# A starting credit of one on six compute semaphores of the dense and MoE loops, with their wait thresholds raised to match

A Trainium2 kernel in raw Bass, reviewed for correctness before it was run.

## The reference

~~~python
import jax, jax.numpy as jnp
from jax import lax
import numpy as np
D_MODEL = 1024
BATCH = 1
SEQ = 256
DEPTH = 2
CHUNK = 64
N_META = 16
POOL_WINDOWS = (2, 4, 8, 16)
N_POOL_GROUPS = len(POOL_WINDOWS)
POOL_GROUP = D_MODEL // N_POOL_GROUPS
CONV_WIDTH = 3
D_FF = 7 * D_MODEL // 2
N_EXPERTS = 8
TOP_K = 2
EPS = 1e-6
N_POOL_LAYERS = (DEPTH + 1) // 2
N_CONV_LAYERS = DEPTH // 2
kernel_name = "hybrid_pool_shortconv_moe_encoder"
def rms_norm(x, g):
    xf = x.astype(jnp.float32)
    y = xf * lax.rsqrt(jnp.mean(xf * xf, axis=-1, keepdims=True) + EPS)
    return (y * g.astype(jnp.float32)).astype(x.dtype)
def pool_mixer(h, w_grp, scale):
    T = h.shape[1]
    hf = h.astype(jnp.float32)
    cs = jnp.cumsum(hf, axis=1)
    pos = jnp.arange(1, T + 1, dtype=jnp.float32)[:, None]
    outs = []
    for g, w in enumerate(POOL_WINDOWS):
        sl = slice(g * POOL_GROUP, (g + 1) * POOL_GROUP)
        c = cs[..., sl]
        lower = jnp.pad(c, ((0, 0), (w, 0), (0, 0)))[:, :T]
        mean = (c - lower) / jnp.minimum(pos, float(w))
        d = (mean - hf[..., sl]).astype(h.dtype)
        outs.append(jnp.einsum('btc,cd->btd', d, w_grp[g]))
    return jnp.concatenate(outs, axis=-1) * scale
def conv_mixer(h, w_in, conv_k, w_out):
    bcv = jnp.einsum('btd,de->bte', h, w_in)
    b, c, v = jnp.split(bcv, 3, axis=-1)
    u = c * v
    y = lax.conv_general_dilated(
        u, conv_k[:, None, :], window_strides=(1,), padding=[(CONV_WIDTH - 1, 0)],
        dimension_numbers=('NWC', 'WIO', 'NWC'), feature_group_count=u.shape[-1])
    return jnp.einsum('btd,de->bte', b * y, w_out)
def swiglu(h, w_gate, w_up, w_down):
    a = jnp.einsum('btd,df->btf', h, w_gate)
    u = jnp.einsum('btd,df->btf', h, w_up)
    return jnp.einsum('btf,fd->btd', jax.nn.silu(a) * u, w_down)
def moe_swiglu(h, router, w_gate, w_up, w_down):
    logits = jnp.einsum('btd,de->bte', h, router).astype(jnp.float32)
    top_v, top_i = lax.top_k(logits, TOP_K)
    top_w = jax.nn.softmax(top_v, axis=-1)
    gates = jnp.sum(jax.nn.one_hot(top_i, N_EXPERTS, dtype=jnp.float32) * top_w[..., None], axis=-2)
    gates = gates.astype(h.dtype)
    out = jnp.zeros_like(h)
    for e in range(N_EXPERTS):
        out = out + gates[..., e:e + 1] * swiglu(h, w_gate[e], w_up[e], w_down[e])
    return out
def setup_inputs(seed: int = 0) -> dict:
    key = jax.random.key(seed)
    ks = jax.random.split(key, 20)
    D, F, E, G, Dg = D_MODEL, D_FF, N_EXPERTS, N_POOL_GROUPS, POOL_GROUP
    Lp, Lc = N_POOL_LAYERS, N_CONV_LAYERS
    nrm = lambda k, s, sc: jax.random.normal(k, s, jnp.float32) * sc
    gain = lambda k, s: 1.0 + 0.05 * jax.random.normal(k, s, jnp.float32)
    return {
        "x": nrm(ks[0], (BATCH, SEQ, D), 1.0),
        "meta_tokens": nrm(ks[1], (N_META, D), 1.0),
        "pool_norm": gain(ks[2], (Lp, D)),
        "pool_w": nrm(ks[3], (Lp, G, Dg, Dg), Dg ** -0.5),
        "pool_scale": gain(ks[4], (Lp, D)),
        "dense_norm": gain(ks[5], (Lp, D)),
        "dense_w_gate": nrm(ks[6], (Lp, D, F), D ** -0.5),
        "dense_w_up": nrm(ks[7], (Lp, D, F), D ** -0.5),
        "dense_w_down": nrm(ks[8], (Lp, F, D), F ** -0.5),
        "conv_norm": gain(ks[9], (Lc, D)),
        "conv_w_in": nrm(ks[10], (Lc, D, 3 * D), D ** -0.5),
        "conv_kernel": nrm(ks[11], (Lc, CONV_WIDTH, D), CONV_WIDTH ** -0.5),
        "conv_w_out": nrm(ks[12], (Lc, D, D), D ** -0.5),
        "moe_norm": gain(ks[13], (Lc, D)),
        "moe_router": nrm(ks[14], (Lc, D, E), D ** -0.5),
        "moe_w_gate": nrm(ks[15], (Lc, E, D, F), D ** -0.5),
        "moe_w_up": nrm(ks[16], (Lc, E, D, F), D ** -0.5),
        "moe_w_down": nrm(ks[17], (Lc, E, F, D), F ** -0.5),
        "final_norm": gain(ks[18], (D,)),
    }
def reference(x, meta_tokens, pool_norm, pool_w, pool_scale, dense_norm, dense_w_gate, dense_w_up,
              dense_w_down, conv_norm, conv_w_in, conv_kernel, conv_w_out, moe_norm, moe_router,
              moe_w_gate, moe_w_up, moe_w_down, final_norm):
    B = x.shape[0]
    meta = jnp.broadcast_to(meta_tokens[None].astype(x.dtype), (B, N_META, x.shape[-1]))
    h = jnp.concatenate([meta, x], axis=1)
    for i in range(DEPTH):
        j = i // 2
        if i % 2 == 0:
            h = h + pool_mixer(rms_norm(h, pool_norm[j]), pool_w[j], pool_scale[j])
            h = h + swiglu(rms_norm(h, dense_norm[j]), dense_w_gate[j], dense_w_up[j], dense_w_down[j])
        else:
            h = h + conv_mixer(rms_norm(h, conv_norm[j]), conv_w_in[j], conv_kernel[j], conv_w_out[j])
            h = h + moe_swiglu(rms_norm(h, moe_norm[j]), moe_router[j], moe_w_gate[j], moe_w_up[j],
                               moe_w_down[j])
    out = rms_norm(h, final_norm)
    return out[:, N_META:]
_drawn_inputs = setup_inputs
def setup_inputs(seed=0):
    import zlib
    import numpy as np
    out = dict(_drawn_inputs(seed))
    spreads = {}
    factors = {}
    for name, (base, spread) in spreads.items():
        noise = np.random.default_rng([zlib.crc32(name.encode()), seed]).standard_normal(out[name].shape)
        drawn = base * np.exp(spread * noise) if base else spread * noise
        out[name] = __import__('jax').numpy.asarray(drawn.astype(out[name].dtype))
    for name, factor in factors.items():
        out[name] = (out[name] * factor).astype(out[name].dtype)
    return out
~~~

## The kernel before

This version passed the check below.

Parts that the change does not touch are left out, as marked.

~~~python
from contextlib import ExitStack
import concourse.bass as bass
from concourse import mybir
ACT = mybir.ActivationFunctionType
ALU = mybir.AluOpType
AX_X = mybir.AxisListType.X
F32 = mybir.dt.float32
F32R = mybir.dt.float32r
I32 = mybir.dt.int32
U32 = mybir.dt.uint32
P = 128
def build_encoder(nc, x, meta_tokens, pool_norm, pool_w, pool_scale, dense_norm, dense_w_gate,
                  dense_w_up, dense_w_down, conv_norm, conv_w_in, conv_kernel, conv_w_out,
                  moe_norm, moe_router, moe_w_gate, moe_w_up, moe_w_down, final_norm, out):
    SEQ, D = x.shape[1], x.shape[2]
    N_META = meta_tokens.shape[0]
    T = SEQ + N_META
    F = dense_w_gate.shape[2]
    E = moe_router.shape[2]
    TAPS = conv_kernel.shape[1]
    GROUPS, GW = pool_w.shape[1], pool_w.shape[2]
    WINDOWS = (2, 4, 8, 16)
    EPS = 1e-6
    KD = D // P
    KF = F // P
    NS = SEQ + TAPS - 1
    OLD = T - NS
    TT = SEQ // P
    STEPS = F // 512
    assert (KD, TT, GW, GROUPS, E, KF, STEPS, TAPS) == (8, 2, 256, 4, 8, 28, 7, 3)
    RING = 7
    GRAN, SUB = 2048, 1024
    G_GU = 1
    G_DN = G_GU + 2 * KF // 2
    G_CI = G_DN + KF // 2
    G_CO = G_CI + 3 * D // 256
    G_MOE = G_CO + D // 256
    PASS_G = 6 * STEPS
    PASS_S = 2 * PASS_G
    Q_MOE = 2 * G_MOE
    LEAD = 4
    assert PASS_G % RING == 0 and (4 * KF // 4) % RING == 0
    with ExitStack() as ctx:
        def sem(name):
            return ctx.enter_context(nc.semaphore(name))
# ... lines 46 to 53 left out
        A_RAW, A_HI, A_LO = region(RING * GRAN * 4), region(RING * SUB * 4), region(RING * SUB * 4)
        A_AH, A_AL = region(KF * NS * 4), region(KF * NS * 4)
        A_NH, A_NL = region(KD * NS * 4), region(KD * NS * 4)
        A_XN, A_X = region(KD * T * 4), region(KD * T * 4)
# ... lines 58 to 60 left out
        X = place("X", A_X, [P, KD, T], F32)
# ... lines 62 to 110 left out
        ps = ctx.enter_context(nc.psum_tensor("ps", [P, 8, 512], F32))
        PN, PS, DN, CN, MN, CK = 0, KD, 2 * KD, 3 * KD, 4 * KD, 5 * KD
# ... lines 113 to 120 left out
        dn_ready, co_ready = sem("dn_ready"), sem("co_ready")
        dsilu, dmul, dhid_hi, dhid_lo = sem("dsilu"), sem("dmul"), sem("dhid_hi"), sem("dhid_lo")
        c_copied, u_made, z_made, z_hi_done, z_lo_done = (
            sem("c_copied"), sem("u_made"), sem("z_made"), sem("z_hi_done"), sem("z_lo_done"))
# ... lines 125 to 129 left out
        t_ready, y_zero, gath_ready, comb_ready, pt_ready = (
            sem("t_ready"), sem("y_zero"), sem("gath_ready"),
            sem("comb_ready"), sem("pt_ready"))
        silu_done, mul_done, mTh_done, mTl_done, yh_done, yl_done = (
            sem("silu_done"), sem("mul_done"), sem("mTh_done"), sem("mTl_done"), sem("yh_done"), sem("yl_done"))
        xgh_done, xgl_done, pT_done, gs_done, pick_done, comb_added = (
            sem("xgh_done"), sem("xgl_done"), sem("pT_done"), sem("gs_done"), sem("pick_done"), sem("comb_added"))
        ss_fin, rt_fin, o_done = sem("ss_fin"), sem("rt_fin"), sem("o_done")
        def raw_slot(g):
            return g % RING
        def up_step(s):
            return 0 if s == 0 else 12 * s - 4
        def up_end(s):
            return up_step(s) + 7
        def turn_after(s):
            return 12 * s + 11 if s < STEPS - 1 else PASS_S - 5
        block = ctx.enter_context(nc.Block())
        @block.sync
        def _(sp):
# ... lines 149 to 166 left out
            for n in range(STEPS):
                gate_up(G_GU + 2 * n, 0, slice(256 * n, 256 * n + 256))
            with sp.Fori(1, 2) as it:
                for n in range(STEPS):
                    gate_up(G_GU + 2 * n + 2 * RING, (it - 1) * 2,
                            bass.ds(256 * STEPS * it + 256 * n, 256))
            for n in range(2 * STEPS):
                half, i = divmod(n, STEPS)
                load(G_DN + n, 0, dense_w_down[0, 512 * i:512 * i + 512, 512 * half:512 * half + 512]
                     .rearrange("(k p) f -> p k f", p=P), "p (k f) -> p k f", k=4)
            for n in range(3 * KD // 2):
# ... lines 178 to 212 left out
                sp.wait_ge(o_done, tt + 1)
                sp.dma_start(out[0, tt * P:(tt + 1) * P, :], racc[:, tt, :]).then_inc(out_done, 16)
            sp.wait_ge(out_done, 16 * TT)
        @block.gpsimd
        def _(pool):
            pool.memset(ones[:, :], 1.0).then_inc(consts, 1)
            pool.memset(ident[:, :], 0.0).then_inc(consts, 1)
            pool.memset(eps, EPS).then_inc(consts, 1)
            pool.memset(hp[:, 0:1], 0.0).then_inc(consts, 1)
            pool.iota(iota[:, :], pattern=[[1, P]], base=0, channel_multiplier=0,
                      allow_small_or_imprecise_dtypes=True).then_inc(consts, 1)
            pool.memset(slot_of[:, :, :], -1.0).then_inc(consts, 1)
            pool.wait_ge(consts, 6)
            pool.affine_select(out=ident[:, :], in_=ident[:, :], compare_op=ALU.not_equal, fill=1.0,
                               base=0, pattern=[[-1, P]], channel_multiplier=1).then_inc(consts, 1)
            pool.affine_select(out=before[:, :], in_=ones[:, :], compare_op=ALU.is_gt, fill=0.0,
                               base=0, pattern=[[1, P]], channel_multiplier=-1).then_inc(consts, 1)
            pool.wait_ge(sub_done, Q_MOE)
            pool.memset(y_hi[:, :].bitcast(F32), 0.0).then_inc(arena_zero, 1)
            pool.memset(y_lo[:, :].bitcast(F32), 0.0).then_inc(arena_zero, 1)
            pool.memset(pickT[:, :, :].bitcast(F32), 0.0).then_inc(arena_zero, 1)
            pool.memset(slot_gate, 0.0).then_inc(arena_zero, 1)
        @block.scalar
        def _(act):
            prm_src = [(pool_norm, 1), (pool_scale, 1), (dense_norm, 1), (conv_norm, 1), (moe_norm, 1)]
            row = 0
            for src, _ in prm_src:
                act.dma_start(param_rows[row:row + KD, :], src[0].rearrange("(c p) -> c p", p=P)).then_inc(prm_in, 16)
                row += KD
            act.dma_start(param_rows[row:row + TAPS * KD, :],
                          conv_kernel[0].rearrange("t (c p) -> (t c) p", p=P)).then_inc(prm_in, 16)
            act.dma_start(r32[:, :, :], moe_router[0].rearrange("(k p) e -> p k e", p=P)).then_inc(rout_in, 16)
            def hi(q, turns=0):
                if q % 2 == 0:
                    g = q // 2
                    act.wait_ge(raw_full[raw_slot(g)], 16 * (g // RING + 1) + 16 * turns)
                if q >= RING:
                    act.wait_ge(sub_done, q - RING + 1 + 2 * RING * turns)
                nc.scalar.activation(w_hi[:, q % RING, :],
                                     raw[:, raw_slot(q // 2), (q % 2) * SUB:(q % 2 + 1) * SUB],
                                     ACT.Copy).then_inc(hi_done, 1)
            def squares(nn, col, n, chunks=range(KD)):
                for c in chunks:
                    act.wait_ge(x_new, KD * (nn - 1) + c + 1)
                    nc.scalar.activation(xn[:, c * T:c * T + n], X[:, c, col:col + n], ACT.Square).then_inc(sq_done, 1)
            def root(nn, bank, n):
                act.wait_ge(ss_ready, nn + 1)
                nc.scalar.activation(ps[:, bank, 0:n], ps[:, bank, 0:n], ACT.Sqrt, bias=eps,
                                     scale=1.0 / D).then_inc(rt_done, 1)
# ... lines 262 to 271 left out
                                 ACT.Copy).then_inc(x_act, 1)
            act.wait_ge(x_act, 3)
            act.wait_ge(x_dve, 3)
            for c in range(KD):
                nc.scalar.activation(xn[:, c * T:(c + 1) * T], X[:, c, :], ACT.Square).then_inc(sq_done, 1)
            act.wait_ge(consts, 8)
            root(0, 7, T)
            hi(0)
            hi(1)
            norm_hi(0, NS)
            for q in range(2, 2 + LEAD):
                hi(q)
            squares(1, OLD, NS)
            root(1, 4, NS)
            norm_hi(1, NS)
            sg = xn[:, 0:2 * 2 * NS].rearrange("p (b m t) -> p b m t", b=2, m=2)
            hf = xn[:, 2 * 2 * NS:4 * 2 * NS].rearrange("p (b m t) -> p b m t", b=2, m=2)
            act.wait_ge(nl_done, 2 * KD)
            with act.Fori(0, 2) as it:
                for n in range(STEPS):
                    q = 2 * G_GU + 4 * n + LEAD
                    hi(q, 2 * it)
                    hi(q + 1, 2 * it)
                    act.wait_ge(sub_done, 2 * G_GU + 4 * (STEPS * it + n) + 2)
                    act.wait_ge(dmul, STEPS * it + (n - 1 if n >= 2 else 0))
                    b = n % 2
                    nc.scalar.activation(sg[:, b], ps[:, 4 * b:4 * b + 2, 0:NS], ACT.Silu).then_inc(dsilu, 1)
                    hi(q + 2, 2 * it)
                    hi(q + 3, 2 * it)
                    act.wait_ge(dmul, STEPS * it + n + 1)
                    nc.scalar.activation(hid_hi[:, bass.ds(2 * STEPS * it + 2 * n, 2), :], hf[:, b], ACT.Copy).then_inc(dhid_hi, 1)
            q = 2 * G_DN + LEAD
            for _ in range(2 * STEPS):
                hi(q)
                q += 1
            squares(2, OLD, NS, range(4))
            for _ in range(2 * STEPS):
                hi(q)
                q += 1
            squares(2, OLD, NS, range(4, KD))
            root(2, 7, NS)
            norm_hi(2, NS)
            cs = xn[:, 0:2 * NS].rearrange("p (m t) -> p m t", m=2)
            zf = xn[:, 6 * NS:6 * NS + 2 * SEQ].rearrange("p (m t) -> p m t", m=2)
            act.wait_ge(nl_done, 3 * KD)
            for j in range(KD // 2):
                hi(q)
                hi(q + 1)
                act.wait_ge(sub_done, 2 * G_CI + 6 * j + 2)
                if j:
                    act.wait_ge(u_made, j)
                nc.scalar.activation(cs, ps[:, 0:2, 0:NS], ACT.Copy).then_inc(c_copied, 1)
                for i in range(2, 6):
                    hi(q + i)
# ... lines 326 to 330 left out
                q += 1
            act.wait_ge(rout_in, 16)
            nc.scalar.activation(r_hi[:, :, :], r32[:, :, :], ACT.Copy).then_inc(rh_done, 1)
            squares(3, N_META, SEQ)
            root(3, 6, SEQ)
            norm_hi(3, SEQ)
            act.wait_ge(nl_done, 4 * KD)
            for i in range(2 * TT):
                act.wait_ge(rT_ready, i + 1)
                nc.scalar.activation(racc[:, i // 2, 512 * (i % 2):512 * (i % 2) + 512], ps[:, i, :],
                                     ACT.Copy).then_inc(racc_done, 1)
            act.wait_ge(dlog, 1)
            nc.scalar.activation(gw[:, 1, :], gw[:, 0, :], ACT.Exp).then_inc(elog, 1)
            for i in range(2 * TT):
                act.wait_ge(hnT_ready, i + 1)
                nc.scalar.activation(hn_hi[:, i // 2, 512 * (i % 2):512 * (i % 2) + 512],
                                     ps[:, (4, 5, 7, 0)[i], :], ACT.Copy).then_inc(hn_hi_done, 1)
            act.wait_ge(hnT_ready, 4 * TT)
            act.dma_start(gfin[:, :], final_norm.rearrange("(a d) -> a d", a=1).to_broadcast([P, D])).then_inc(gfin_in, 16)
            def gathered(t):
                act.wait_ge(gath_ready, t + 1)
                nc.scalar.activation(xg_hi[:, :, :], ps[:, 6:8, :], ACT.Copy).then_inc(xgh_done, 1)
            def y_high(t):
                act.wait_ge(sub_done, Q_MOE + PASS_S * t)
                act.wait_ge(gs_done, t)
                nc.scalar.activation(y_hi[:, :], ps[:, 4:6, :], ACT.Copy, scale=slot_gate).then_inc(yh_done, 1)
            act.wait_ge(arena_zero, 4)
            act.wait_ge(y_zero, 1)
            gathered(0)
            act.wait_ge(route_done, 1)
            n_pass = act.value_load(npass[0:1, 0:1], min_val=E, max_val=2 * E)
            with act.Fori(0, n_pass) as t:
                turns = t * (PASS_S // (2 * RING))
                for r in range(PASS_S):
                    if r == 3:
                        y_high(t)
                    for s in range(STEPS):
                        if r == up_step(s) + 7:
                            act.wait_ge(sub_done, Q_MOE + PASS_S * t + up_step(s) + 4)
                            act.wait_ge(mul_done, STEPS * t + s)
                            nc.scalar.activation(silu_m[:, :], ps[:, 0, :], ACT.Silu).then_inc(silu_done, 1)
                        if r == turn_after(s) + 3:
                            act.wait_ge(t_ready, STEPS * t + s + 1)
                            nc.scalar.activation(mT_hi[:, :, :], ps[:, 2, :], ACT.Copy).then_inc(mTh_done, 1)
                    if r == up_end(2) + 4:
                        act.wait_ge(pt_ready, t + 1)
                        nc.scalar.activation(pickT[:, :, :], ps[:, 3, 0:TT * P], ACT.Copy).then_inc(pT_done, 1)
                    if r == PASS_S - 1:
                        gathered(t + 1)
                    hi(Q_MOE + r, turns)
            y_high(n_pass)
            act.wait_ge(comb_added, TT * n_pass + TT)
            for tt in range(TT):
                nc.scalar.activation(junk[:, :], racc[:, tt, :], ACT.Square, accum_out=ssum[:, tt:tt + 1]).then_inc(ss_fin, 1)
                act.wait_ge(ss_fin, tt + 1)
            nc.scalar.activation(rstd, ssum, ACT.Sqrt, bias=eps, scale=1.0 / D).then_inc(rt_fin, 1)
        @block.vector
        def _(dve):
            steps = [0]
            def link(ins):
                steps[0] += 1
                ins.then_inc(dve_step, 1)
                dve.wait_ge(dve_step, steps[0])
            def lo(q, turns=0):
                dve.wait_ge(hi_done, q + 1 + 2 * RING * turns)
                nc.vector.tensor_tensor(w_lo[:, q % RING, :],
                                        raw[:, raw_slot(q // 2), (q % 2) * SUB:(q % 2 + 1) * SUB],
                                        w_hi[:, q % RING, :].bitcast(F32), ALU.subtract).then_inc(lo_done, 1)
            def norm_lo(nn, c, n):
                dve.wait_ge(nh_done, KD * nn + c + 1)
                nc.vector.tensor_tensor(n_lo[:, c, 0:n], xn[:, c * T:c * T + n], n_hi[:, c, 0:n].bitcast(F32),
                                        ALU.subtract).then_inc(nl_done, 1)
            def norm(nn, bank, col, n, gain):
                dve.wait_ge(rt_done, nn + 1)
                link(nc.vector.reciprocal(ps[:, bank, 0:n], ps[:, bank, 0:n]))
                for c in range(KD):
                    nc.vector.scalar_tensor_tensor(out=xn[:, c * T:c * T + n], in0=X[:, c, col:col + n],
                                                   scalar=prm[:, gain + c:gain + c + 1], in1=ps[:, bank, 0:n],
                                                   op0=ALU.mult, op1=ALU.mult).then_inc(xn_done, 1)
                    if c:
                        norm_lo(nn, c - 1, n)
                norm_lo(nn, KD - 1, n)
            dve.wait_ge(xT_ready, 1)
# ... lines 414 to 423 left out
            for c in range(KD):
# ... lines 425 to 431 left out
                while reach < w:
                    first += reach
                    link(nc.vector.tensor_tensor(dst[:, first:1 + T], src[:, first:1 + T],
                                                 src[:, first - reach:1 + T - reach], ALU.add))
                    src, dst = dst, (sb if dst is sa else sa)
                    reach *= 2
                o = xn[:, c * T:c * T + NS]
# ... lines 439 to 445 left out
                                                         op0=ALU.mult, op1=ALU.subtract)
                ins.then_inc(xn_done, 1)
                if c:
                    norm_lo(0, c - 1, NS)
            norm_lo(0, KD - 1, NS)
            for q in range(2, 2 + LEAD):
                lo(q)
            for c in range(KD):
                dve.wait_ge(sub_done, c // 4 + 1)
                nc.vector.scalar_tensor_tensor(out=X[:, c, OLD:T], in0=ps[:, c, 0:NS],
                                               scalar=prm[:, PS + c:PS + c + 1], in1=X[:, c, OLD:T],
                                               op0=ALU.mult, op1=ALU.add).then_inc(x_new, 1)
            norm(1, 4, OLD, NS, DN)
            sg = xn[:, 0:2 * 2 * NS].rearrange("p (b m t) -> p b m t", b=2, m=2)
            hf = xn[:, 2 * 2 * NS:4 * 2 * NS].rearrange("p (b m t) -> p b m t", b=2, m=2)
            with dve.Fori(0, 2) as it:
                for n in range(STEPS):
                    q = 2 * G_GU + 4 * n + LEAD
                    lo(q, 2 * it)
                    lo(q + 1, 2 * it)
                    lo(q + 2, 2 * it)
                    b = n % 2
                    dve.wait_ge(dsilu, STEPS * it + n + 1)
                    dve.wait_ge(sub_done, 2 * G_GU + 4 * (STEPS * it + n) + 4)
                    dve.wait_ge(dhid_lo, STEPS * it + (n - 1 if n >= 2 else 0))
                    nc.vector.tensor_tensor(hf[:, b], sg[:, b], ps[:, 4 * b + 2:4 * b + 4, 0:NS],
                                            ALU.mult).then_inc(dmul, 1)
                    lo(q + 3, 2 * it)
                    dve.wait_ge(dhid_hi, STEPS * it + n + 1)
                    at_ = bass.ds(2 * STEPS * it + 2 * n, 2)
                    nc.vector.tensor_tensor(hid_lo[:, at_, :], hf[:, b], hid_hi[:, at_, :].bitcast(F32),
                                            ALU.subtract).then_inc(dhid_lo, 1)
            q = 2 * G_DN + LEAD
            for half in range(2):
                for _ in range(2 * STEPS):
                    lo(q)
                    q += 1
                for c in range(4 * half, 4 * half + 4):
                    if c % 4 < 3:
                        dve.wait_ge(dn_ready, 3 * half + c % 4 + 1)
                    else:
                        dve.wait_ge(sub_done, 2 * G_DN + 2 * STEPS * (half + 1))
                    nc.vector.tensor_tensor(X[:, c, OLD:T], ps[:, (c + 4) % 8, 0:NS], X[:, c, OLD:T], ALU.add).then_inc(x_new, 1)
            norm(2, 7, OLD, NS, CN)
            cs = xn[:, 0:2 * NS].rearrange("p (m t) -> p m t", m=2)
            u = xn[:, 2 * NS:4 * NS].rearrange("p (m t) -> p m t", m=2)
            y = xn[:, 4 * NS:4 * NS + 2 * SEQ].rearrange("p (m t) -> p m t", m=2)
            zf = xn[:, 6 * NS:6 * NS + 2 * SEQ].rearrange("p (m t) -> p m t", m=2)
            for j in range(KD // 2):
# ... lines 495 to 505 left out
                for m in range(2):
                    for k in range(TAPS):
                        tap = prm[:, CK + KD * k + 2 * j + m:CK + KD * k + 2 * j + m + 1]
                        if k == 0:
                            link(nc.vector.tensor_scalar(y[:, m], u[:, m, 0:SEQ], tap, None, ALU.mult))
                        else:
                            link(nc.vector.scalar_tensor_tensor(out=y[:, m], in0=u[:, m, k:k + SEQ], scalar=tap,
                                                                in1=y[:, m], op0=ALU.mult, op1=ALU.add))
# ... lines 514 to 528 left out
            for c in range(KD):
                if c % 2 == 0:
                    dve.wait_ge(co_ready, c // 2 + 1)
                else:
                    dve.wait_ge(sub_done, 2 * G_CO + c + 1)
                nc.vector.tensor_tensor(X[:, c, N_META:T], ps[:, (c + 6) % 8, 0:SEQ], X[:, c, N_META:T],
# ... lines 535 to 579 left out
                nc.vector.tensor_copy(xg_lo[:, 4:8, :], ps[:, 0, :].rearrange("p (k t) -> p k t", k=4)).then_inc(xgl_done, 1)
            def y_low(t):
                dve.wait_ge(yh_done, t + 1)
                nc.vector.scalar_tensor_tensor(out=y_lo[:, :], in0=ps[:, 4:6, :].rearrange("p a n -> p (a n)"), scalar=slot_gate,
                                               in1=y_hi[:, :].bitcast(F32), op0=ALU.mult,
                                               op1=ALU.subtract).then_inc(yl_done, 1)
            def combined(t):
                for tt in range(TT):
                    b = (6, 2)[tt]
                    dve.wait_ge(comb_ready, TT * t + tt + 1)
                    nc.vector.tensor_tensor(racc[:, tt, :], ps[:, b:b + 2, :].rearrange("p a n -> p (a n)"),
                                            racc[:, tt, :], ALU.add).then_inc(comb_added, 1)
            gathered(0)
            dve.wait_ge(route_done, 1)
            n_pass = dve.value_load(npass[0:1, 0:1], min_val=E, max_val=2 * E)
            with dve.Fori(0, n_pass) as t:
                turns = t * (PASS_S // (2 * RING))
                for r in range(PASS_S):
                    if r == 3:
                        y_low(t)
                    if r == 7 + 3:
                        combined(t)
                    for s in range(STEPS):
                        if r == up_end(s) + 3:
                            dve.wait_ge(silu_done, STEPS * t + s + 1)
                            dve.wait_ge(sub_done, Q_MOE + PASS_S * t + up_end(s) + 1)
                            nc.vector.tensor_tensor(hid_m[:, :], silu_m[:, :], ps[:, 1, :], ALU.mult).then_inc(mul_done, 1)
                        if r == turn_after(s) + 3:
                            dve.wait_ge(mTh_done, STEPS * t + s + 1)
                            nc.vector.tensor_tensor(mT_lo[:, :, :], ps[:, 2, :].rearrange("p (k t) -> p k t", k=4),
                                                    mT_hi[:, :, :].bitcast(F32), ALU.subtract).then_inc(mTl_done, 1)
                    if r == up_end(2) + 3:
                        dve.wait_ge(pT_done, t + 1)
                        nc.vector.tensor_copy(slot_gate, ps[:, 3, TT * P:TT * P + 1]).then_inc(gs_done, 1)
                        make_pick(t + 1)
                    if r == PASS_S - 1:
                        gathered(t + 1)
                    lo(Q_MOE + r, turns)
            y_low(n_pass)
            combined(n_pass)
            dve.wait_ge(rt_fin, 1)
            dve.wait_ge(gfin_in, 16)
            link(nc.vector.reciprocal(rstd, rstd))
            for tt in range(TT):
                nc.vector.scalar_tensor_tensor(out=racc[:, tt, :], in0=racc[:, tt, :], scalar=rstd[:, tt:tt + 1],
                                               in1=gfin[:, :], op0=ALU.mult, op1=ALU.mult).then_inc(o_done, 1)
        @block.tensor
        def _(pe):
            mm = nc.tensor.matmul
            def use(q, turns=0):
                pe.wait_ge(lo_done, q + 1 + 2 * RING * turns)
            def features(bank, n, sub_col, q, mov_hi, mov_lo, first, last):
                wh = w_hi[:, q % RING, sub_col:sub_col + P]
                wl = w_lo[:, q % RING, sub_col:sub_col + P]
                mm(ps[:, bank, 0:n], wh, mov_hi, start=first, stop=False)
                mm(ps[:, bank, 0:n], wh, mov_lo, start=False, stop=False)
                return mm(ps[:, bank, 0:n], wl, mov_hi, start=False, stop=last)
# ... lines 637 to 650 left out
                    last.then_inc(xT_ready, 1)
            R = T - 2 * P
            for c in range(KD):
                last = nc.tensor.transpose(ps[:, 4, c * R:(c + 1) * R], tok[0:R, 2, c * P:(c + 1) * P], ident[0:R, 0:R])
            last.then_inc(xT_ready, 1)
            mean_square(0, 7, T)
            for g in range(GROUPS):
                q = g // 2
                use(q)
                for m in range(2):
                    for k in range(2):
                        c = 2 * g + k
                        pe.wait_ge(nl_done, c + 1)
                        last = features(2 * g + m, NS, (g % 2) * 2 * GW + k * GW + m * P, q,
                                        n_hi[:, c, :], n_lo[:, c, :], k == 0, k == 1)
                if g % 2:
                    last.then_inc(sub_done, 1)
            pe.wait_ge(x_new, 5)
            mean_square(1, 4, NS)
            pe.wait_ge(nh_done, 2 * KD)
            with pe.Fori(0, 2) as it:
                for n in range(STEPS):
                    q = 2 * G_GU + 4 * n
                    b = 4 * (n % 2)
                    pe.wait_ge(dmul, STEPS * it + (n - 1 if n >= 2 else 0))
                    for part in range(2):
                        for s in range(2):
                            use(q, 2 * it)
                            for m in range(2):
                                for k in range(4):
                                    c = 4 * s + k
                                    if n == 0 and part == 0:
                                        pe.wait_ge(nl_done, KD + c + 1)
                                    last = features(b + 2 * part + m, NS, k * 256 + m * P, q, n_hi[:, c, :], n_lo[:, c, :],
                                                    c == 0, c == KD - 1)
                            last.then_inc(sub_done, 1)
                            q += 1
            q = 2 * G_DN
            for half in range(2):
                pe.wait_ge(dmul, 2 * STEPS - 1 + half)
                for i in range(2 * STEPS):
                    use(q)
                    if half == 0:
                        pe.wait_ge(dhid_lo, i + 1)
                    for c in range(4):
                        for k in range(2):
                            f = 2 * i + k
                            last = features((4 * half + c + 4) % 8, NS, k * 512 + c * P, q, hid_hi[:, f, :], hid_lo[:, f, :],
                                            f == 0, f == KF - 1)
                        if i == 2 * STEPS - 1 and c < 3:
                            last.then_inc(dn_ready, 1)
                    last.then_inc(sub_done, 1)
                    q += 1
            pe.wait_ge(x_new, KD + 4)
            mean_square(2, 7, NS)
            for j in range(KD // 2):
                for part in range(3):
                    for s in range(2):
                        use(q)
                        if j and s == 0:
                            pe.wait_ge((c_copied, u_made, z_made)[part], j)
                        for m in range(2):
                            for k in range(4):
                                c = 4 * s + k
                                if j == 0 and part == 0 and m == 0:
                                    pe.wait_ge(nl_done, 2 * KD + c + 1)
                                last = features(2 * part + m, NS, k * 256 + m * P, q, n_hi[:, c, :], n_lo[:, c, :],
                                                c == 0, c == KD - 1)
# ... lines 719 to 773 left out
                last = mm(ps[:, 6, 64:64 + E], ones[:, :], mask[:, tt, :], start=(tt == 0), stop=(tt == TT - 1))
            last.then_inc(pos_ready, 1)
            pe.wait_ge(racc_done, 4)
            turn_normed(n_hi, 3, 0)
            turn_normed(n_lo, 0, 1)
            turn_normed(n_lo, 1, 2)
            turn_normed(n_lo, 2, 3)
            pe.wait_ge(hn_hi_done, 1)
            turn_normed(n_lo, 3, 4)
            pe.wait_ge(arena_zero, 4)
            pe.wait_ge(hn_hi_done, 4)
            pe.wait_ge(hn_lo_done, 4)
            for h in range(2):
                last = mm(ps[:, 4 + h, :], y_hi[:, 0:P], y_lo[:, 0:512], start=True, stop=True)
            last.then_inc(y_zero, 1)
            def gather(t):
                for src, banks in ((hn_hi, (6, 7)), (hn_lo, (3, 0))):
                    for c in range(KD):
                        for tt in range(TT):
                            last = mm(ps[:, banks[c // 4], (c % 4) * P:(c % 4 + 1) * P], src[:, tt, c * P:(c + 1) * P],
                                      pick[:, tt, :], start=(tt == 0), stop=(tt == TT - 1))
                last.then_inc(gath_ready, 1)
            def combine(t):
                pe.wait_ge(yl_done, t + 1)
                pe.wait_ge(pT_done, t)
                for tt in range(TT):
                    for h in range(2):
                        o = ps[:, (6, 2)[tt] + h, :]
                        mm(o, pickT[:, tt, :], y_hi[:, 512 * h:512 * h + 512], start=True, stop=False)
                        last = mm(o, pickT[:, tt, :], y_lo[:, 512 * h:512 * h + 512], start=False, stop=True)
                    last.then_inc(comb_ready, 1)
            def stream(bank, q, turns, piece, k, tok_hi, tok_lo, first, last_one):
                o = ps[:, bank, :]
                wh = w_hi[:, q % RING, piece * 512:piece * 512 + 512]
                wl = w_lo[:, q % RING, piece * 512:piece * 512 + 512]
                mm(o, tok_hi, wh, start=first, stop=False)
                mm(o, tok_hi, wl, start=False, stop=False)
                return mm(o, tok_lo, wh, start=False, stop=last_one)
            pe.wait_ge(pick_done, 1)
            pe.wait_ge(route_done, 1)
            gather(0)
            n_pass = pe.value_load(npass[0:1, 0:1], min_val=E, max_val=2 * E)
            with pe.Fori(0, n_pass) as t:
                turns = t * (PASS_S // (2 * RING))
                r = 0
                def up_like(bank):
                    nonlocal r
                    for i in range(4):
                        q = Q_MOE + r
                        use(q, turns)
                        for k in range(2):
                            c = 2 * i + k
                            last = stream(bank, q, turns, k, k, xg_hi[:, c, :], xg_lo[:, c, :], c == 0, c == KD - 1)
                        last.then_inc(sub_done, 1)
                        r += 1
                def turn_hidden(s):
                    pe.wait_ge(mul_done, STEPS * t + s + 1)
                    if s == 0:
                        pe.wait_ge(comb_added, TT * t + TT)
                    for k in range(4):
                        last = nc.tensor.transpose(ps[:, 2, k * P:(k + 1) * P], hid_m[:, k * P:(k + 1) * P], ident[:, :])
                    last.then_inc(t_ready, 1)
                def down(s):
                    nonlocal r
                    pe.wait_ge(mTl_done, STEPS * t + s + 1)
                    for k in range(4):
                        q = Q_MOE + r
                        use(q, turns)
                        for h in range(2):
                            last = stream(4 + h, q, turns, h, k, mT_hi[:, k, :], mT_lo[:, k, :], s == 0 and k == 0,
                                          s == STEPS - 1 and k == 3)
                        last.then_inc(sub_done, 1)
                        r += 1
                for s in range(STEPS):
                    if s == 0:
                        pe.wait_ge(xgh_done, t + 1)
                        pe.wait_ge(xgl_done, t + 1)
                    pe.wait_ge(silu_done, STEPS * t + s)
                    up_like(0)
                    if s >= 1:
                        turn_hidden(s - 1)
                    pe.wait_ge(mul_done, STEPS * t + s)
                    up_like(1)
                    if s == 0:
                        combine(t)
                    if s == 2:
                        pe.wait_ge(comb_added, TT * t + TT)
                        for tt in range(TT):
                            nc.tensor.transpose(ps[:, 3, tt * P:(tt + 1) * P], pick[:, tt, :].bitcast(F32), ident[:, :])
                        for tt in range(TT):
                            last = mm(ps[:, 3, TT * P:TT * P + 1], pick[:, tt, :].bitcast(F32),
                                      gates[:, tt, bass.ds(t % E, 1)], start=(tt == 0), stop=(tt == TT - 1))
                        last.then_inc(pt_ready, 1)
                    if s >= 1:
                        down(s - 1)
                pe.wait_ge(pick_done, t + 2)
                pe.wait_ge(pT_done, t + 1)
                pe.wait_ge(gs_done, t + 1)
                pe.wait_ge(silu_done, STEPS * t + STEPS)
                gather(t + 1)
                turn_hidden(STEPS - 1)
                down(STEPS - 1)
            combine(n_pass)
_INS = ["x", "meta_tokens", "pool_norm", "pool_w", "pool_scale", "dense_norm", "dense_w_gate", "dense_w_up",
        "dense_w_down", "conv_norm", "conv_w_in", "conv_kernel", "conv_w_out", "moe_norm", "moe_router",
        "moe_w_gate", "moe_w_up", "moe_w_down", "final_norm"]
def kernel(**inputs):
    import numpy as np
    import concourse.bacc as bacc
    from concourse import mybir as mb
    from concourse.bass_utils import run_bass_kernel_spmd
    nc = bacc.Bacc("TRN2", target_bir_lowering=False, num_devices=1)
    arrays, args = {}, []
    for name in _INS:
        a = np.ascontiguousarray(inputs[name])
        arrays[name] = a
        args.append(nc.dram_tensor(name, a.shape, mb.dt.from_np(a.dtype), kind="ExternalInput").ap())
    o = nc.dram_tensor("out", arrays["x"].shape, mb.dt.from_np(arrays["x"].dtype), kind="ExternalOutput").ap()
    build_encoder(nc, *args, o)
    r = run_bass_kernel_spmd(nc, [arrays], core_ids=[0])
    return r.results[0]["out"]
~~~

## The change

Several waits inside the runtime loops have a threshold that evaluates to zero on the first trip, because there is no earlier producer to wait for. The change gives `silu_done`, `pT_done`, `dmul`, `dhid_lo`, `mul_done` and `gs_done` one credit each at the head of the engine that also produces them. Every threshold on those semaphores rises by one, so first-trip waits become ordinary waits for a positive value. The ordering between engines and the arithmetic stay the same.

~~~diff
--- before.py
+++ after.py
@@ -233,8 +233,10 @@
             pool.memset(pickT[:, :, :].bitcast(F32), 0.0).then_inc(arena_zero, 1)
             pool.memset(slot_gate, 0.0).then_inc(arena_zero, 1)
         @block.scalar
         def _(act):
+            act.sem_inc(silu_done, 1)
+            act.sem_inc(pT_done, 1)
             prm_src = [(pool_norm, 1), (pool_scale, 1), (dense_norm, 1), (conv_norm, 1), (moe_norm, 1)]
             row = 0
             for src, _ in prm_src:
                 act.dma_start(param_rows[row:row + KD, :], src[0].rearrange("(c p) -> c p", p=P)).then_inc(prm_in, 16)
@@ -292,14 +294,14 @@
                     q = 2 * G_GU + 4 * n + LEAD
                     hi(q, 2 * it)
                     hi(q + 1, 2 * it)
                     act.wait_ge(sub_done, 2 * G_GU + 4 * (STEPS * it + n) + 2)
-                    act.wait_ge(dmul, STEPS * it + (n - 1 if n >= 2 else 0))
+                    act.wait_ge(dmul, 1 + STEPS * it + (n - 1 if n >= 2 else 0))
                     b = n % 2
                     nc.scalar.activation(sg[:, b], ps[:, 4 * b:4 * b + 2, 0:NS], ACT.Silu).then_inc(dsilu, 1)
                     hi(q + 2, 2 * it)
                     hi(q + 3, 2 * it)
-                    act.wait_ge(dmul, STEPS * it + n + 1)
+                    act.wait_ge(dmul, 1 + STEPS * it + n + 1)
                     nc.scalar.activation(hid_hi[:, bass.ds(2 * STEPS * it + 2 * n, 2), :], hf[:, b], ACT.Copy).then_inc(dhid_hi, 1)
             q = 2 * G_DN + LEAD
             for _ in range(2 * STEPS):
                 hi(q)
@@ -351,9 +353,9 @@
                 act.wait_ge(gath_ready, t + 1)
                 nc.scalar.activation(xg_hi[:, :, :], ps[:, 6:8, :], ACT.Copy).then_inc(xgh_done, 1)
             def y_high(t):
                 act.wait_ge(sub_done, Q_MOE + PASS_S * t)
-                act.wait_ge(gs_done, t)
+                act.wait_ge(gs_done, 1 + t)
                 nc.scalar.activation(y_hi[:, :], ps[:, 4:6, :], ACT.Copy, scale=slot_gate).then_inc(yh_done, 1)
             act.wait_ge(arena_zero, 4)
             act.wait_ge(y_zero, 1)
             gathered(0)
@@ -366,9 +368,9 @@
                         y_high(t)
                     for s in range(STEPS):
                         if r == up_step(s) + 7:
                             act.wait_ge(sub_done, Q_MOE + PASS_S * t + up_step(s) + 4)
-                            act.wait_ge(mul_done, STEPS * t + s)
+                            act.wait_ge(mul_done, 1 + STEPS * t + s)
                             nc.scalar.activation(silu_m[:, :], ps[:, 0, :], ACT.Silu).then_inc(silu_done, 1)
                         if r == turn_after(s) + 3:
                             act.wait_ge(t_ready, STEPS * t + s + 1)
                             nc.scalar.activation(mT_hi[:, :, :], ps[:, 2, :], ACT.Copy).then_inc(mTh_done, 1)
@@ -385,8 +387,12 @@
                 act.wait_ge(ss_fin, tt + 1)
             nc.scalar.activation(rstd, ssum, ACT.Sqrt, bias=eps, scale=1.0 / D).then_inc(rt_fin, 1)
         @block.vector
         def _(dve):
+            dve.sem_inc(dmul, 1)
+            dve.sem_inc(dhid_lo, 1)
+            dve.sem_inc(mul_done, 1)
+            dve.sem_inc(gs_done, 1)
             steps = [0]
             def link(ins):
                 steps[0] += 1
                 ins.then_inc(dve_step, 1)
@@ -466,9 +472,9 @@
                     lo(q + 2, 2 * it)
                     b = n % 2
                     dve.wait_ge(dsilu, STEPS * it + n + 1)
                     dve.wait_ge(sub_done, 2 * G_GU + 4 * (STEPS * it + n) + 4)
-                    dve.wait_ge(dhid_lo, STEPS * it + (n - 1 if n >= 2 else 0))
+                    dve.wait_ge(dhid_lo, 1 + STEPS * it + (n - 1 if n >= 2 else 0))
                     nc.vector.tensor_tensor(hf[:, b], sg[:, b], ps[:, 4 * b + 2:4 * b + 4, 0:NS],
                                             ALU.mult).then_inc(dmul, 1)
                     lo(q + 3, 2 * it)
                     dve.wait_ge(dhid_hi, STEPS * it + n + 1)
@@ -600,17 +606,17 @@
                     if r == 7 + 3:
                         combined(t)
                     for s in range(STEPS):
                         if r == up_end(s) + 3:
-                            dve.wait_ge(silu_done, STEPS * t + s + 1)
+                            dve.wait_ge(silu_done, 1 + STEPS * t + s + 1)
                             dve.wait_ge(sub_done, Q_MOE + PASS_S * t + up_end(s) + 1)
                             nc.vector.tensor_tensor(hid_m[:, :], silu_m[:, :], ps[:, 1, :], ALU.mult).then_inc(mul_done, 1)
                         if r == turn_after(s) + 3:
                             dve.wait_ge(mTh_done, STEPS * t + s + 1)
                             nc.vector.tensor_tensor(mT_lo[:, :, :], ps[:, 2, :].rearrange("p (k t) -> p k t", k=4),
                                                     mT_hi[:, :, :].bitcast(F32), ALU.subtract).then_inc(mTl_done, 1)
                     if r == up_end(2) + 3:
-                        dve.wait_ge(pT_done, t + 1)
+                        dve.wait_ge(pT_done, 1 + t + 1)
                         nc.vector.tensor_copy(slot_gate, ps[:, 3, TT * P:TT * P + 1]).then_inc(gs_done, 1)
                         make_pick(t + 1)
                     if r == PASS_S - 1:
                         gathered(t + 1)
@@ -671,9 +677,9 @@
             with pe.Fori(0, 2) as it:
                 for n in range(STEPS):
                     q = 2 * G_GU + 4 * n
                     b = 4 * (n % 2)
-                    pe.wait_ge(dmul, STEPS * it + (n - 1 if n >= 2 else 0))
+                    pe.wait_ge(dmul, 1 + STEPS * it + (n - 1 if n >= 2 else 0))
                     for part in range(2):
                         for s in range(2):
                             use(q, 2 * it)
                             for m in range(2):
@@ -686,13 +692,13 @@
                             last.then_inc(sub_done, 1)
                             q += 1
             q = 2 * G_DN
             for half in range(2):
-                pe.wait_ge(dmul, 2 * STEPS - 1 + half)
+                pe.wait_ge(dmul, 1 + 2 * STEPS - 1 + half)
                 for i in range(2 * STEPS):
                     use(q)
                     if half == 0:
-                        pe.wait_ge(dhid_lo, i + 1)
+                        pe.wait_ge(dhid_lo, 1 + i + 1)
                     for c in range(4):
                         for k in range(2):
                             f = 2 * i + k
                             last = features((4 * half + c + 4) % 8, NS, k * 512 + c * P, q, hid_hi[:, f, :], hid_lo[:, f, :],
@@ -794,9 +800,9 @@
                                       pick[:, tt, :], start=(tt == 0), stop=(tt == TT - 1))
                 last.then_inc(gath_ready, 1)
             def combine(t):
                 pe.wait_ge(yl_done, t + 1)
-                pe.wait_ge(pT_done, t)
+                pe.wait_ge(pT_done, 1 + t)
                 for tt in range(TT):
                     for h in range(2):
                         o = ps[:, (6, 2)[tt] + h, :]
                         mm(o, pickT[:, tt, :], y_hi[:, 512 * h:512 * h + 512], start=True, stop=False)
@@ -826,9 +832,9 @@
                             last = stream(bank, q, turns, k, k, xg_hi[:, c, :], xg_lo[:, c, :], c == 0, c == KD - 1)
                         last.then_inc(sub_done, 1)
                         r += 1
                 def turn_hidden(s):
-                    pe.wait_ge(mul_done, STEPS * t + s + 1)
+                    pe.wait_ge(mul_done, 1 + STEPS * t + s + 1)
                     if s == 0:
                         pe.wait_ge(comb_added, TT * t + TT)
                     for k in range(4):
                         last = nc.tensor.transpose(ps[:, 2, k * P:(k + 1) * P], hid_m[:, k * P:(k + 1) * P], ident[:, :])
@@ -847,13 +853,13 @@
                 for s in range(STEPS):
                     if s == 0:
                         pe.wait_ge(xgh_done, t + 1)
                         pe.wait_ge(xgl_done, t + 1)
-                    pe.wait_ge(silu_done, STEPS * t + s)
+                    pe.wait_ge(silu_done, 1 + STEPS * t + s)
                     up_like(0)
                     if s >= 1:
                         turn_hidden(s - 1)
-                    pe.wait_ge(mul_done, STEPS * t + s)
+                    pe.wait_ge(mul_done, 1 + STEPS * t + s)
                     up_like(1)
                     if s == 0:
                         combine(t)
                     if s == 2:
@@ -866,11 +872,11 @@
                         last.then_inc(pt_ready, 1)
                     if s >= 1:
                         down(s - 1)
                 pe.wait_ge(pick_done, t + 2)
-                pe.wait_ge(pT_done, t + 1)
-                pe.wait_ge(gs_done, t + 1)
-                pe.wait_ge(silu_done, STEPS * t + STEPS)
+                pe.wait_ge(pT_done, 1 + t + 1)
+                pe.wait_ge(gs_done, 1 + t + 1)
+                pe.wait_ge(silu_done, 1 + STEPS * t + STEPS)
                 gather(t + 1)
                 turn_hidden(STEPS - 1)
                 down(STEPS - 1)
             combine(n_pass)
~~~

## The check

The check is the build for the chip, then a run in the instruction-level simulator with its race detector on. The run must end, and the outputs must be finite and agree with the reference within bounds. The ways it can end:

A. it passes
B. a data race: two accesses to the same memory (SBUF, PSUM or DRAM) that nothing orders, a PSUM bank conflict among them
C. a semaphore race: a wait that different increments can meet, or an increment or clear that is not ordered with a wait and can change what the wait sees
D. deadlock or hang: instructions wait on each other for ever, whether the build finds the cycle, the simulator stops, or the run times out
E. NaN or inf turns up in an output or on the way
F. wrong values: finite, but they differ from the reference by more than the check allows
G. a read of memory that was never written or still holds another tile's data, or an access out of bounds
H. the build refuses the kernel: no space, an operand or instruction that the hardware rules do not allow, or a check of the builder such as low-precision accumulation
I. the chip stops the program with an error

## The review, before the run

The change moves no data access. The risks are a threshold left unshifted (one increment too weak), a threshold shifted without its credit (a hang), or a credit that races with the real increments.

**Who raises each semaphore.**
- ACT raises `silu_done` (the `ACT.Silu` into `silu_m`) and `pT_done` (the copy into `pickT`). Their credits are the first two instructions of the ACT body.
- DVE raises `dmul`, `dhid_lo`, `mul_done` and `gs_done`. Their credits are the first four instructions of the DVE body.
- Each semaphore keeps one producing engine, and the credit precedes every real increment in that engine's program order. No other engine can supply the first count.
- The Trainium skill's page on PSUM warns that a sequencer-only increment does not wait for engine work dispatched before it. Nothing precedes these increments, and they claim no data, so firing at once is correct.
- No credit stands behind a wait, so none can be held up.

**`dmul`: 1 + 14 increments.**
- ACT waits for `1 + STEPS * it + (n - 1 if n >= 2 else 0)` and `1 + STEPS * it + n + 1`. The largest is 1+7+6+1 = 15, which equals the total.
- PE waits for 1 on the first trip, met by the credit. On `it = 1, n = 0` it waits for 8, meaning seven products, as before.
- The down projection waits for `1 + 2 * STEPS - 1 + half`, which is 14 and then 15. That is 13 and then 14 products, unchanged.

**`dhid_lo`: 1 + 14.** The DVE wait before rewriting `hf[:, b]` is shifted. PE waits for `1 + i + 1`, from 2 to 15, so the last equals the total.

**`silu_done`: 1 + 7 per pass.**
- DVE waits for `1 + STEPS * t + s + 1`.
- PE waits for `1 + STEPS * t + s` before overwriting bank 0, and for `1 + STEPS * t + STEPS` before `gather(t + 1)`.
- At t=0, s=0 PE needs 1, which is the credit. Had only the credit been added, `up_like(0)` could overwrite bank 0 before the previous SiLU read it. The shift prevents that.

**`mul_done`: 1 + 7 per pass.** ACT before rewriting `silu_m`, PE before `up_like(1)`, and `turn_hidden` are all shifted. For s=6, `turn_hidden` needs 1+7t+7, exactly the count after that pass's seventh product.

**`pT_done`: 1 + 1 per pass.**
- DVE waits for `1 + t + 1` before reading the gate column and rebuilding `pick`.
- PE waits for the same value before the next gather, and `combine(t)` waits for `1 + t`.
- `combine(0)` passes on the credit. Its `pickT` is the zero fill, covered by PE's earlier `arena_zero` wait of 4. `combine(n_pass)` needs 1 + n_pass, the final total.

**`gs_done`: 1 + 1 per pass.** `y_high(t)` needs `1 + t`, so it uses `slot_gate` from the previous pass. `y_high(0)` is covered by the `arena_zero` wait. The trailing `y_high(n_pass)` needs 1 + n_pass, the final total. PE waits for `1 + t + 1`.

**Reuse of buffers in flight.** Banks 0 to 3, `silu_m`, `hid_m`, `hf`, `pickT` and `slot_gate` keep the same producer instance behind each visible wait, because credit and threshold cancel.

**Loops and expressions.** The `Fori` loops do not clear semaphores. An integer to the left of a loop expression is already used in `Q_MOE + PASS_S * t`, and `t + 1` is already formed with `n_pass`.

**Untouched.** Shapes, dtypes, layouts, memory initialisation and numerics are as in the passing version.

**Least trust.** Some omitted stretches, such as the body of `make_pick`, might hold an unshifted wait on one of the six, which would be one too weak. Every consumer these buffers need is visible and shifted, so that is unlikely. The other residual risk is whether the builder and the race detector accept a bare `sem_inc` on ACT and DVE. It is ordered ahead of all later increments, so no semaphore race should follow.

Chances: A 84%, B 4%, C 4%, D 2%, E 0.5%, F 1%, G 0.5%, H 3.5%, I 0.5%.

Forecast: A

## The result

The version passed the check.

## Which parts matter

Each of these was run through the same check:

- the change without its part at lines 301 to 370 (from `act.wait_ge(dmul, STEPS * it + n + 1)`) of the kernel before: failed with a data race ("RaceCondition: Single-core race (core 0) / WRITE(xn_53) without proper synchronization with prior op READ(xn_53) which is Activation instruction #56, but this WRITE is only synchronized with Activation instructions through #54. / Prior Instruction I-766 : ACT Activation out=[dt.float32r@hid_hi_56_set:R[Activation_tmp_764][[7224, 128], [1, 516]]] in=[dt.float32@xn_53_set+1032:[[2176, 128], [1, 516]], 0, 1, 0] func=ActivationFunctionType.Copy  update:S[dhid_hi]++1")
- the change without its part at lines 389 to 604 (from `steps = [0]`) of the kernel before: deadlocked ("DeadlockException: Deadlock detected! / simulate(): machine quiescent with 10 timeline(s) still parked — deadlock: /   core 0 I-124: parked on SemWait { wait: SyncWait { sync_type: semaphore, id: 113, ant_name: Some("lo_done"), wait_mode: sem_ge_imm, wait_value: Some(10), wait_reg: None }, receive_overhead_ns: 0 }")
- the change without its part at lines 851 to 872 (from `pe.wait_ge(silu_done, STEPS * t + s)`) of the kernel before: passed the check

## Why

**Why it holds.** Each of the six semaphores still has one producing engine. Its credit is a bare `sem_inc` at the head of that engine's body, before any wait and before any real increment. Every visible threshold on these semaphores rises by the same one. Each visible wait is therefore met by the same producer instance as in the earlier version, which passed, or by the credit where the old threshold was zero.

**The read of `hf` on ACT.** What orders it is `act.wait_ge(dmul, 1 + STEPS * it + n + 1)`.
- The first run left out this shift, together with the ACT shifts on `gs_done` and `mul_done`. It failed with a data race.
- Counting the credit, the old threshold is met after n products instead of n + 1. ACT could then copy `hf[:, b]` into `hid_hi` before DVE wrote that step's product.
- The message fits. The read starts at element 1032 of `xn`, which is 2 * 2 * 258, the start of `hf` with b = 0.
- The activations around it in code order are `hi(q + 2)`, `hi(q + 3)`, then the copy. Before its product DVE has run `lo(q + 2, 2 * it)`, which waits for `hi(q + 2)`, two activations before the copy. That agrees with #54 against #56. The trip is not identified.
- The message does not test the `gs_done` and `mul_done` shifts in that group.

**The DVE credits.** The second run left out the four DVE credits and two DVE shifts. It deadlocked. In code order on the first dense trip:
- PE stands at `pe.wait_ge(dmul, 1 + ...)`, which needs 1, before its first `use` of the loop.
- ACT has run `hi(6)` and `hi(7)` and stands at `act.wait_ge(sub_done, ...)` for 4. The pool part has raised `sub_done` only to 2, and the next increments are PE's, after PE's wait.
- DVE reaches `lo(8)`, which needs `hi(8)`. On ACT that follows the SiLU. DVE's first `dmul` increment comes later still.

So PE waits for DVE, DVE for ACT, and ACT for PE. The credit meets PE's wait and opens the ring. The printed parked wait, `lo_done` at 10, is downstream. The visible waiter on `lo_done` is `use`, which PE has not reached in this loop, so that wait most likely sits in a line left out.

**PE's MoE waits.** The third run left five shifts out: `silu_done`, `mul_done`, and the `pT_done`, `gs_done` and `silu_done` waits before `gather(t + 1)`. It passed, so these shifts are not needed for the check. Other lines carry the order:
- Bank 0: `up_like(0)` at s = 1 begins with `use` at r = 8. That needs `lo`, hence `hi`, at r = 8, and ACT issues the SiLU for s = 0 at r = 7, before that `hi`. For s ≥ 2 the SiLU is at 12s − 9 and the use at 12s − 4. The last SiLU of a pass is at r = 75, and PE has used r = 79 before the gather.
- Bank 1: `turn_hidden(s - 1)` has already waited for `1 + 7t + s` on `mul_done`. At s = 0 the previous pass's `turn_hidden(STEPS - 1)` did so.
- Before `gather(t + 1)`, `pe.wait_ge(pick_done, t + 2)` is kept. DVE calls `make_pick(t + 1)` after the `slot_gate` copy, which follows its own shifted `pT_done` wait. This assumes that `pick_done` rises inside `make_pick`, whose body is left out.

**Not settled.** Not run: the ACT credits left out alone, the `dhid_lo` and DVE `pT_done` shifts alone, the `combine` and `turn_hidden` shifts alone, and the PE `dmul` shifts alone.

## On a chip

The credits assume that all six semaphores stand at zero when the kernel begins; nothing shown settles that for a chip. The Trainium skill's page on PSUM says that a sequencer-only increment can fire before earlier engine work has finished; by the code no engine work precedes these credits, so that hazard does not arise here.

## The review in hindsight

The forecast was right. The deciding step was that one producer per semaphore puts the credit first in program order, so credit and threshold cancel; the `dmul` and `dhid_lo` totals of 15 also hold.

There is one real flaw. The review said: "Had only the credit been added, `up_like(0)` could overwrite bank 0 before the previous SiLU read it. The shift prevents that." It took the `silu_done` wait as the only order on bank 0. The run without that shift passed. `use(q, turns)` inside `up_like` already puts PE behind a later `hi` of the same ACT stream, as the positions 7 against 8 and 12s − 9 against 12s − 4 show.

The shift that a run showed to bear load, ACT's second `dmul` wait, was listed with its numbers, but the read of `hf` that it guards was not spelled out.

## What to carry to other kernels

When a semaphore gets a starting credit, raise every threshold on it by the same amount and place the credit in its sole producer's stream ahead of every wait. A threshold left behind is one increment weak and can race, as ACT's read of `hf` did; raised thresholds without the credits can hang on the first trip. Before calling any one wait essential, look for other waits that already imply it: five PE waits here could stay one count weak and the check still passed.
